# A change to a kernel

A Trainium2 kernel in raw Bass. Each change is traced through the code before it is run; then its result is given, and at the end why.

## The inputs

From the reference program:

~~~python
D_MODEL = 1024
BATCH = 1
SEQ = 256
DEPTH = 4
N_MIXERS = 3
CHUNK = 64
LN_EPS = 1e-5
RMS_EPS = 1e-6
L2_EPS = 1e-6
DN_ALPHA = (2 * DEPTH) ** 0.25
DN_BETA = (8 * DEPTH) ** -0.25
D_FF = ((8 * D_MODEL + 3 * 256 - 1) // (3 * 256)) * 256
GDN_DK = 128
GDN_DV = 128
GDN_HEADS = D_MODEL // GDN_DK
GDN_KEY = GDN_HEADS * GDN_DK
GDN_VAL = GDN_HEADS * GDN_DV
GDN_CONV = 4
GDN_QKV = 2 * GDN_KEY + GDN_VAL
GDN_IN = GDN_QKV + GDN_VAL + 2 * GDN_HEADS
HGRN_DK = 128
HGRN_HEADS = D_MODEL // HGRN_DK
HGRN_DV = D_MODEL // HGRN_HEADS
HGRN_IN = 4 * D_MODEL
GLA_HEADS = 4
GLA_KEY = D_MODEL // 2
GLA_DK = GLA_KEY // GLA_HEADS
GLA_VAL = D_MODEL
GLA_DV = GLA_VAL // GLA_HEADS
GLA_RANK = 16
GLA_TAU = 16.0
GLA_IN = 2 * GLA_KEY + 2 * GLA_VAL + GLA_RANK
N_GDN = (DEPTH + 2) // 3
N_HGRN = (DEPTH + 1) // 3
N_GLA = DEPTH // 3
F32 = jnp.float32
DEPTH_2 = 2
GROUP_WIDTH = D_MODEL // 4
HEAD_DIM = 64
N_HEADS_GROUP = GROUP_WIDTH // HEAD_DIM
D_MIX = 4 * GROUP_WIDTH
MOBA_TOPK = 3
def setup_inputs(seed=0):
    out = dict(first_inputs(seed))
    for name, value in second_inputs(seed + 1).items():
        if name != "x":
            out[name + "_2"] = value
    return out
def setup_inputs(seed=0):
    import zlib
    import numpy as np
    out = dict(_drawn_inputs(seed))
    spreads = {}
    factors = {'gdn_norm_w': 7.412,
     'hgrn_lb_logits': 8.0,
     'hgrn_norm_w': 8.0,
     'gla_b_gk': 6.282,
     'gla_norm_w': 8.0,
     'ssm_conv_b_2': 4.29,
     'ffn_conv_b_2': 3.595}
    for name, (base, spread) in spreads.items():
        noise = np.random.default_rng([zlib.crc32(name.encode()), seed]).standard_normal(out[name].shape)
        drawn = base * np.exp(spread * noise) if base else spread * noise
        out[name] = __import__('jax').numpy.asarray(drawn.astype(out[name].dtype))
    for name, factor in factors.items():
        out[name] = (out[name] * factor).astype(out[name].dtype)
    return out
~~~

## The kernel

This version passes the check below. Parts that the changes do not touch are left out, as marked.

~~~python
from contextlib import ExitStack
import numpy as np
import concourse.bass as bass
from concourse import mybir
F32 = mybir.dt.float32
F32R = mybir.dt.float32r
I32 = mybir.dt.int32
U32 = mybir.dt.uint32
ACT = mybir.ActivationFunctionType
ALU = mybir.AluOpType
AX = mybir.AxisListType
P = 128
T = 256
D = 1024
KT = D // P
DEPTH = 4
# ... lines 17 to 20 left out
RING = 6
HI = 3
EXTRA = HI
SLOT = 2048
HALF = 128
ALL = slice(0, T)
# ... lines 27 to 32 left out
CHUNK = 4 * P
# ... lines 34 to 56 left out
    def tick(self, *key):
        self._value()
        self.n += 1
        loop = self.book.loop
        if key:
            self.book.marks[(self.name,) + key] = (self.n, loop and loop.name)
        return self.sem, 1
    def name_also(self, *key):
        self.book.marks[(self.name,) + key] = (self.n, None)
    def at(self, *key, ago=0):
        n, name = self.book.marks[(self.name,) + key] if self.book.written else \
            self.book.marks.get((self.name,) + key, (1, None))
        if name is not None:
            stride = self.book.strides.get((name, self.name), 0)
            loop = self.book.loop
            if loop is not None and loop.name == name:
                return self.sem, (n - ago * stride) + loop.i * stride
            n += stride * (self.book.strides.get((name, "count"), 1) - 1)
        return self.sem, n
# ... lines 76 to 108 left out
    def release(self, signal, *key):
        self.book.marks[("free",) + self.where[key]] = signal.sem, signal.n
# ... lines 111 to 117 stand in the diff
        u = [(2048, 256, how, "v", 0) for how in ("tok0", "tok1")]
        u += [(2048 + 512, 256, how, "v", 1) for how in ("tok0", "tok1")]
        u += [(1024 + 256 * i, 256, "cm", "f", 2 * i) for i in range(4)]
        u += [(256 * i, 256, "cm", "qsilu", 2 * i) for i in range(4)]
        u += [(3072 + 256 * i, 256, "cm", "gate", 2 * i) for i in range(4)]
    elif kind == "gla":
# ... lines 124 to 126 left out
        u += [(256 * i, 256, "cm", "qscaled", 2 * i) for i in range(2)]
        u += [(512 + 256 * i, 256, "cm", "k", 2 * i) for i in range(2)]
        u += [(2048 + 256 * i, 256, "cm", "gate", 2 * i) for i in range(4)]
# ... lines 130 to 140 stand in the diff
PT_TILES = 9
R_MIXG, R_MIXB, R_FFNG, R_FFNB = 0, 32, 64, 96
R_RMSMIX, R_RMSFFN, R_LB, R_GDN, R_HGRN, R_GLA, R_BGK = 0, 16, 32, 64, 66, 67, 69
R_CONVB, R_SSMG, R_KVG, R_QG0, R_QG1, R_MOBAG, R_MLAG, R_HEADG, R_SSMD = 73, 81, 85, 87, 89, 91, 95, 99, 111
FFN_BIAS = (PT_FFN + 3) * P
def build(nc, A, out, book, layers=len(CHAIN)):
    book.restart()
    with ExitStack() as ctx:
# ... lines 149 to 159 left out
        ring = sb("ring", [P, RING, SLOT])
# ... lines 161 to 163 left out
        pj = sb("pj", [P, 32, T])
# ... lines 165 to 171 left out
        rows = sb("rows", [16, 6, T])
# ... lines 173 to 176 left out
        head = sb("head", [8, 8])
        lbs = sb("lbs", [P, 8, KT])
        hssm = sb("hssm", [4, 4])
# ... lines 180 to 201 left out
        at = mats[:, 8:16, :]
# ... lines 203 to 205 left out
        w_extra = over("w_extra", [P, SLOT], "pj", 16 * T)
        w_lo = over("w_lo", [P, RING, SLOT], "ring")
# ... lines 208 to 219 left out
        ct_t, yb_t = (a[:, :, :].rearrange("p (h c) n -> p h (c n)", c=2) for a in (ct, yb))
# ... lines 221 to 226 left out
        mlaw = flat(inv)[:, 2048:3328]
# ... lines 228 to 243 left out
        def ssm_decay(h):
            return dec[:, h, :] if h < 2 else flat(inv)[:, 3328 + TRI * (h - 2):3328 + TRI * (h - 1)]
# ... lines 246 to 273 left out
        w_loaded = [sem(f"w_loaded{i}") for i in range(RING)]
# ... lines 275 to 277 left out
        mla_loaded = sem("mla_loaded")
# ... lines 279 to 281 left out
        pool_setup, dve_setup, act_setup, pe_setup = map(signal, ("pool_setup", "dve_setup", "act_setup", "pe_setup"))
        pe_unit = signal("pe_unit")
        act_hi, dve_hi, dve_lo, pool_lo = map(signal, ("act_hi", "dve_hi", "dve_lo", "pool_lo"))
        act_proj, dve_conv = map(signal, ("act_proj", "dve_conv"))
        pe_gdn, act_gdn, dve_gdn, pool_gdn = map(signal, ("pe_gdn", "act_gdn", "dve_gdn", "pool_gdn"))
        pe_gla, act_gla, dve_gla, pool_gla = map(signal, ("pe_gla", "act_gla", "dve_gla", "pool_gla"))
        pe_four, act_four, dve_four, pool_four = map(signal, ("pe_four", "act_four", "dve_four", "pool_four"))
# ... lines 289 to 292 left out
        sizes, hi_by, low_share = [], [], []
        def unit_plan(size, engine, share):
# ... lines 295 to 304 stand in the diff
            for n in range(4):
                unit_plan(SLOT, "act" if turn and n == 0 else "dve", 8)
                hi_slot.append(EXTRA if turn and n == 0 else (n - turn) % HI)
# ... lines 308 to 314 left out
        for n, slot in enumerate(hi_slot):
# ... lines 316 to 320 left out
                    rank[what][n] = len(rank[what]) + 1
        def of_unit(sig, u, i=None):
# ... lines 323 to 328 stand in the diff
        def lo_done(u, i=None):
            return [(sig.sem, rank[what][u] if i is None else i * RING + rank[what][u])
                    for sig, what in ((dve_lo, "low"), (pool_lo, "pool")) if u in rank[what]]
# ... lines 332 to 336 left out
        def param_rows(tile, row, src, width=P, col=0):
            n = src.shape[0]
            PARAM_LOADS.append((stage[row:row + n, tile * P + col:tile * P + col + width], src))
        def tiles_of(ap):
            return ap.rearrange("a (t c) -> (a t) c", c=P)
        for l in range(2):
# ... lines 343 to 350 stand in the diff
            param_rows(PT_MISC, R_MOBAG, A["moba_qk_g_2"].rearrange("l a c -> (l a) c"), 64, 64 * half)
            d = A["ssm_d_2"].rearrange("l (a b) -> (l a) b", b=2)[:, half:half + 1].rearrange("r (b c) -> r b c", b=1)
            PARAM_LOADS.append((stage[R_SSMD:R_SSMD + 4, PT_MISC * P + 64 * half:PT_MISC * P + 64 * half + 64]
# ... lines 354 to 364 left out
        for dst, col, name in ((head, 0, "gdn_a_log"), (head, 2, "gdn_dt_bias"), (hssm, 0, "ssm_a_log_2"), (hssm, 2, "ssm_dt_bias_2")):
# ... lines 366 to 370 left out
        def _(pe):
            unit = fillers = 0
            def products(u, outs, tiles, width, moving, first=True, last=True, i=None, high_ready=None, low_ready=None):
# ... lines 374 to 377 left out
                pe.wait_ge(*hi_done(u, i))
# ... lines 379 to 396 left out
            def token_products(u, bank, t, k0, tiles, moving, c=0, width=CHUNK, first=True, last=True, i=None,
# ... lines 398 to 401 left out
                rows_of = slice(t * HALF, (t + 1) * HALF)
# ... lines 403 to 425 left out
            def half_after_norm(u, bank, t, norm, rows_banks=(None, None), left_came=False, before_last=None):
                if not left_came:
                    rows_to_channels(norm, t, 0, rows_banks[0])
                left = token_products(u, bank, t, 0, 4, (xh, xl), first=True, last=False,
# ... lines 430 to 440 left out
            def pair_after_norm(u, banks_, norm, keys, third):
# ... lines 442 to 445 left out
                for m, key in zip(half_after_norm(u, banks_[1], 1, norm, left_came=True), keys):
                    m.then_inc(*pe_unit.tick(*key))
            def token_pair(u, banks_, keys):
                for kh in range(2):
# ... lines 450 to 452 left out
                    m.then_inc(*pe_unit.tick(*keys[kh]))
            def rows_to_channels(n, t, c, bank=None):
                b = psum.claim(pe, "xT", n, t, c, bank=bank)
                pe.wait_ge(*((x_loaded, 16) if n < 0 else dve_norm.at("normed", n, t, c)))
                src = normed_rows(n)
# ... lines 458 to 468 left out
            def project(layer, kind, norm):
                nonlocal unit
                psum.next = 4
                for n, (c0, w, how, name, idx) in enumerate(units_in(kind)):
                    if how == "tok0":
# ... lines 474 to 481 left out
                        continue
# ... lines 483 to 488 stand in the diff
                                rows_to_channels(norm, t, c)
                        ready = all_rows(norm)
# ... lines 491 to 501 stand in the diff
                        params_to_columns()
                    if kind == "four":
# ... lines 504 to 519 left out
            def out_project(layer):
# ... lines 521 to 530 left out
                for c in range(2):
# ... lines 532 to 534 left out
                    m.then_inc(*pe_unit.tick("out", layer, c, 0))
                    unit += 1
                plain = CHAIN[layer][0] != "four"
                for t in range(2):
                    for c in range(2):
                        rows = (lambda: rows_to_channels(2 * layer, 0, 0, 4)) if plain and t and c else None
                        m = token_products(unit + c, psum.bank("out", layer, t, c), t, 4, 4, (xh, xl), first=False, before_last=rows,
                                           **ready(1, t, c))
                        m.then_inc(*(pe_unit.tick("out", layer, c, 1) if t else pe_norm.tick("out", layer, t, c)))
# ... lines 544 to 556 left out
            def last_downs(layer, ready, between=None):
                nonlocal unit
                early = layer >= DEPTH
                def rows_of(n, t, c):
# ... lines 561 to 607 left out
                    def run():
                        for t in range(2):
                            pe.wait_ge(*dve_ffn.at("hidden", layer, key, t))
                            for j in range(2):
                                m = nc.tensor.transpose(banks[6][:, j * T + t * HALF:j * T + (t + 1) * HALF],
                                                        hidt[:, t, j * P:(j + 1) * P], ident[:, :])
                        m.then_inc(*pe_ffn.tick("hidden T", layer, key))
# ... lines 615 to 833 left out
            def gla(layer, kind):
# ... lines 835 to 868 left out
                for g in range(4):
# ... lines 870 to 872 left out
                    for j in (2 * g, 2 * g + 1):
                        h, v0, v1 = j if kind == "hgrn" else j // 2, vb[:, 0, j * P:(j + 1) * P], vb[:, 1, j * P:(j + 1) * P]
                        c0, c1 = ((2 * (j % 2) + t) * HALF for t in range(2))
# ... lines 876 to 882 left out
            def four_ahead(layer, n):
                if n == 4:
                    b = psum.claim(pe, "c2", layer)
                    pe.wait_ge(*act_four.at("csq", layer))
# ... lines 887 to 894 left out
                    norm_sums(layer, 1)
                elif n == 7:
# ... lines 897 to 911 stand in the diff
                    b = psum.claim(pe, "mlaq", layer, g)
                    for j in range(2):
# ... lines 914 to 930 left out
            def rotated(layer, r):
                b = psum.claim(pe, "rot", layer, r)
                pe.wait_ge(*dve_four.at("roped in", layer, r))
                if r < 2:
                    nc.tensor.matmul(b[:, :], rot64[:, :], two(sq, r), start=True, stop=True)\
                        .then_inc(*pe_four.tick("rot", layer, r))
                else:
                    nc.tensor.matmul(b[0:96, :], rot96[0:96, 0:96], nsq(r)[0:96, :], start=True, stop=True)\
                        .then_inc(*pe_four.tick("rot", layer, r))
            def ssm_rows(layer):
                b = psum.claim(pe, "tok", layer)
                pe.wait_ge(*dve_four.at("rows", layer))
# ... lines 943 to 947 left out
                pe.wait_ge(*act_proj.at("xbc", layer, 1))
# ... lines 949 to 958 left out
            def four(layer):
# ... lines 960 to 1016 left out
                for m in (0, 1, 3, 2):
                    b = psum.claim(pe, "o2", layer, m)
                    pe.wait_ge(*act_four.at("o2", layer, m))
# ... lines 1020 to 1026 left out
            def norm_sums(layer, r):
                b = psum.claim(pe, "n2", layer, r)
                pe.wait_ge(*act_four.at("n2", layer, r))
# ... lines 1030 to 1034 left out
            pe.wait_ge(*pool_setup.at("identity"))
# ... lines 1036 to 1047 left out
        def _(sp):
            unit = 0
            def load(dst, src, i=None):
                nonlocal unit
                if unit >= RING:
                    sp.wait_ge(*of_unit(pe_unit, unit - RING, i))
                half = dst.shape[1] // 2
                for part in (slice(0, half), slice(half, 2 * half)):
                    sp.dma_start(dst[:, part], src[:, part]).then_inc(w_loaded[unit % RING], 16)
                unit += 1
# ... lines 1058 to 1063 stand in the diff
            def half_values(w, l, kh):
                src = w[l, kh * CHUNK:(kh + 1) * CHUNK, 420:2660].rearrange("(k p) (a n) -> p a k n", p=P, a=2)[:, :, :, 92:348]
                return ring[:, unit % RING, :].rearrange("p (k a n) -> p a k n", k=4, a=2), src
            def norm_rows(n):
# ... lines 1068 to 1070 left out
                for j, name in enumerate(names):
                    sp.dma_start(gain(n) if j == 0 else gb[:, 1, :], A[name][l:l + 1, :].to_broadcast([P, D])).then_inc(gb_loaded, 16)
            def small_loads():
                for dst, src in IN_LOADS:
                    sp.dma_start(dst, src, allow_slow_non_contiguous=True).then_inc(in_loaded, 16)
                sp.wait_ge(*pool_setup.at("stage"))
                for dst, src in PARAM_LOADS:
                    sp.dma_start(dst, src, allow_slow_non_contiguous=True).then_inc(param_loaded, 16)
            sp.dma_start(xt[:, :, :], A["x"][0].rearrange("(t p) n -> p t n", p=P)).then_inc(x_loaded, 16)
            for layer, (kind, l) in enumerate(CHAIN[:layers]):
                w_in, w_out = {"gdn": ("gdn_w_in", "gdn_w_out"), "hgrn": ("hgrn_w_in", "hgrn_w_out"),
                               "gla": ("gla_w_in", "gla_w_out"), "four": ("w_in_2", "w_out_2")}[kind]
                if kind == "gla":
                    sp.wait_ge(*pe_gdn.at("o", 0, 3))
                    sp.dma_start(wgk2, A["gla_w_gk2"][l, :, :]).then_inc(gk_loaded, 16)
                for n, (c0, width, how, name, _) in enumerate(units_in(kind)):
# ... lines 1087 to 1098 stand in the diff
                        small_loads()
                for n in range(4):
                    load(*half_columns(A[w_out], l, n % 2 * CHUNK, n // 2))
                f_in, f_out, fl = (A["ffn_w_in"], A["ffn_w_down"], layer) if layer < DEPTH else \
                    (A["ffn_w_in_2"], A["ffn_w_out_2"], l)
                F = F_TILES * P
                w_up = f_in[fl, :, :].rearrange("(k p) n -> p k n", p=P)
                w_down = f_out[fl, :, :].rearrange("(k p) n -> p k n", p=P)
                def ffn_load(what, s, i=None):
                    slot = ring[:, unit % RING, :]
# ... lines 1109 to 1111 left out
                    elif layer < DEPTH:
                        kh = what == "up"
                        src = f_in[fl, kh * CHUNK:(kh + 1) * CHUNK, :].rearrange("(k p) (g n) -> p g k n", p=P, g=2)
                        load(slot.rearrange("p (k g n) -> p g k n", k=4, g=2), src[:, :, :, bass.ds(step * 256, 256)], i)
                    else:
                        src = w_up[:, :, bass.ds(step * 256 + (F if what == "up" else 0), 256)]
# ... lines 1118 to 1124 left out
                sp.wait_ge(*mixer[0].at("o", layer, mixer[1]))
# ... lines 1126 to 1128 left out
                if layer < len(CHAIN) - 1:
                    sp.wait_ge(*dve_norm.at("normed", ffn_norm, 1, 1))
# ... lines 1131 to 1139 left out
            for t in range(2):
                for c in range(2):
                    cols_of = slice(c * CHUNK, (c + 1) * CHUNK)
                    sp.wait_ge(*dve_norm.at("residual", 2 * layers, t, c))
                    sp.dma_start(out[0, t * HALF:(t + 1) * HALF, cols_of], xt[:, t, cols_of]).then_inc(out_stored, 16)
            sp.wait_ge(out_stored, 16 * 4)
        @block.gpsimd
        def _(pool):
            g = nc.gpsimd
            def settled():
                pool.wait_ge(*pool_setup.now())
            def fill(ap, value):
                g.memset(ap, value).then_inc(*pool_setup.tick())
            def keep(ap, pattern, base, row, op=ALU.is_ge, fill_=0.0):
                settled()
                g.affine_select(out=ap, in_=ap, compare_op=op, fill=fill_, base=base, pattern=pattern,
                                channel_multiplier=row).then_inc(*pool_setup.tick())
            fill(ident[:, :], 0.0)
# ... lines 1158 to 1163 stand in the diff
                         (C_HALFPI, float(np.pi / 2)), (C_ONE, 1.0)):
                fill(const[:, c:c + 1], v)
# ... lines 1166 to 1190 left out
            g.memset(const[:, 7:8], 0.0).then_inc(*pool_setup.tick("constants"))
            unit = 0
            def split(count):
                nonlocal unit
                for _ in range(count):
                    if low_share[unit] < 8:
                        part = slice(sizes[unit] * low_share[unit] // 8, sizes[unit])
                        pool.wait_ge(*hi_done(unit))
                        g.tensor_tensor(w_lo[:, unit % RING, part], ring[:, unit % RING, part], high_part(unit)[:, part], ALU.subtract).then_inc(*pool_lo.tick())
# ... lines 1200 to 1207 left out
            for layer, (kind, _) in enumerate(CHAIN[:layers]):
# ... lines 1209 to 1214 left out
                pool.wait_ge(*act_gdn.at("decay", layer, 0))
# ... lines 1216 to 1225 left out
        def _(act):
            def run(sig, out_, in_, func, *key, **kw):
                nc.scalar.activation(out_, in_, func, **kw).then_inc(*sig.tick(*key))
# ... lines 1229 to 1237 left out
            def log1p_exp(sig, ap, in_, *key):
                run(sig, ap, in_, ACT.Abs)
                act.wait_ge(*sig.now())
                run(sig, ap, ap, ACT.Exp, scale=-1.0)
                act.wait_ge(*sig.now())
                run(sig, ap, ap, ACT.Ln, *key, bias=1.0)
# ... lines 1244 to 1249 left out
            def rows_high(n, t, c):
                act.wait_ge(*pe_norm.at("xT", n, t, c))
                run(act_norm, xh[:, 4 * c:4 * c + 4, t * HALF:(t + 1) * HALF],
                    psum.bank("xT", n, t, c)[:, :].rearrange("p (k n) -> p k n", k=4), ACT.Copy, "x hi", n, t, c)
            unit = 0
            def cast(count=1, i=None):
# ... lines 1256 to 1266 stand in the diff
                    s = act_proj
                    if n + HI < len(units_in(kind)):
# ... lines 1269 to 1271 left out
                    if how == "tok1":
                        act.wait_ge(*pe_unit.at("unit", layer, n))
# ... lines 1274 to 1287 left out
                    if name == "conv":
                        act.wait_ge(*dve_conv.at("conv", layer, idx // 2))
                        run(s, pj2(idx), pj2(idx), ACT.Silu, "conv", layer, idx // 2)
                        if n == N_QK:
# ... lines 1292 to 1308 stand in the diff
                        run(s, pj2(24 + idx), b[:, :], ACT.Silu, "gate", layer, idx)
                    elif name == "f":
                        run(s, pj2(8 + idx), b[:, :], ACT.Copy, "f", layer, idx)
# ... lines 1312 to 1316 left out
                    elif name == "gk":
                        run(s, rows[0:16, 4, :], b[0:16, 0:T], ACT.Copy, "gk", layer)
                    elif name == "qscaled":
# ... lines 1320 to 1336 stand in the diff
                    if kind == "gdn" and n == N_CONV + 3:
                        qk_rstds(layer, (6, 7))
                    if kind == "four":
# ... lines 1340 to 1347 left out
                act.wait_ge(*act_proj.now())
                if kind in ("hgrn", "gla"):
                    log_exp_tables()
            def four_ahead(layer, l, n):
                s = act_four
                def n_rstd(r):
                    act.wait_ge(*pe_four.at("n2", layer, r))
                    if r >= 3:
                        act.wait_ge(*(dve_four.at("cn", layer) if r == 3 else dve_four.at("roped in", layer, r - 4)))
                    rows_of = slice(0, P if r < 2 else 96)
                    rstd(s, stat[rows_of, r % 4, :], psum.bank("n2", layer, r)[rows_of, :], ("n2", layer, r), 1.0 / (64 if r < 2 else 96),
                         C_RMS_EPS, "rstd", layer, "n", r)
                if n == 3:
                    act.wait_ge(*act_proj.now())
# ... lines 1362 to 1369 left out
                elif n == 5:
                    act.wait_ge(*act_proj.now())
                    for r in range(2):
                        run(s, nsq(r), pj2(2 * r), ACT.Square, "n2", layer, r)
                    mla_copies(layer)
# ... lines 1375 to 1380 stand in the diff
                elif n == 8:
                    run(act_proj, pj2(16), pj2(16), ACT.Silu, "z", layer)
                    for c in range(4):
                        act.wait_ge(*dve_conv.at("conv", layer, c // 2))
                        run(act_proj, pj[:, 18 + c, :], pj[:, 18 + c, :], ACT.Silu, "xbc", layer, c // 2,
# ... lines 1386 to 1395 stand in the diff
                    act.wait_ge(*pe_four.at("mlaq", layer, g))
                    run(s, yb_t[0:96, 2 * g:2 * g + 2, :].rearrange("p a n -> p (a n)"),
                        psum.bank("mlaq", layer, g)[0:96, :], ACT.Copy, "mlaq", layer, g)
# ... lines 1399 to 1555 left out
            def gdn(layer, l):
# ... lines 1557 to 1581 left out
                def product(lv, g):
                    act.wait_ge(*pe_gdn.at("cx", layer, lv, g))
                    rows_of = slice(0 if lv < 6 else HALF2, HALF)
# ... lines 1585 to 1609 left out
            def gla_decays(layer, kind):
# ... lines 1611 to 1616 left out
                else:
                    for g in range(2):
                        act.wait_ge(*pe_gla.at("gk", layer, g))
                        b = psum.bank("gk", layer, g)
                        for j in range(2):
                            c = 2 * g + j
                            run(s, pj[:, 8 + c, :], b[:, j * T:(j + 1) * T], ACT.Identity, "gk", layer, g,
                                bias=par(PT_MISC * P + R_BGK + c))
# ... lines 1625 to 1668 left out
            def four(layer, l):
# ... lines 1670 to 1673 left out
                for n in range(8 + 4):
                    if n < 8:
# ... lines 1676 to 1683 left out
                        if n % 2 == 0:
                            h = n // 2
                            act.wait_ge(*dve_four.at("z", layer, h))
# ... lines 1687 to 1697 left out
                order = (0, 1, 3, 2)
                for m in order:
# ... lines 1700 to 1702 left out
                    else:
                        act.wait_ge(*dve_four.at("gated", layer))
                        run(s, two(sq, 3), oc4[:, 3, :], ACT.Square, "o2", layer, 3)
                def high(m):
                    act.wait_ge(*dve_four.at("mixed", layer, m))
                    run(s, two(xh, m), two(y, m), ACT.Copy, "mixed hi", layer, m)
                for n, m in enumerate(order):
# ... lines 1710 to 1713 left out
                    if n == 1:
                        high(order[0])
                        high(order[1])
                high(order[2])
                high(order[3])
            for t in range(2):
                for c in range(2):
                    rows_high(-1, t, c)
            cast(HI)
            act.wait_ge(*pool_setup.at("constants"))
            for layer, (kind, l) in enumerate(CHAIN[:layers]):
                mix, after = 2 * layer, 2 * layer + 1
                if kind == "four":
                    if layer == DEPTH:
# ... lines 1728 to 1744 left out
        def _(dve):
# ... lines 1746 to 1748 left out
            def ts(sig, out_, a, s1, op0, s2=None, op1=None, *key):
                if op1 is None:
                    v.tensor_scalar(out_, a, s1, None, op0).then_inc(*sig.tick(*key))
                else:
                    v.tensor_scalar(out_, a, s1, s2, op0, op1).then_inc(*sig.tick(*key))
# ... lines 1754 to 1759 left out
            def conv(sig, dsts, srcs, weights, taps, key, biases=None, interleaved=None):
# ... lines 1761 to 1765 left out
                for back in range(1, taps):
                    dve.wait_ge(*sig.now())
                    for n, (d, s) in enumerate(zip(dsts, srcs)):
                        k = key if back == taps - 1 else ()
                        stt(sig, d[:, back:T], s[:, 0:T - back], weights(n, taps - 1 - back), d[:, back:T],
                            ALU.mult, ALU.add, *k)
            unit = 0
            def split(count=1, i=None):
# ... lines 1774 to 1779 stand in the diff
                        if slot_before[u] is not None:
                            dve.wait_ge(*of_unit(pe_unit, slot_before[u], i))
                        v.tensor_copy(high[:, 0:n], w[:, 0:n]).then_inc(*dve_hi.tick())
                    dve.wait_ge(*hi_done(u, i))
                    v.tensor_tensor(w_lo[:, u % RING, 0:share], w[:, 0:share], high[:, 0:share], ALU.subtract).then_inc(*dve_lo.tick())
                unit += count
            def hidden_parts(par_, *key):
                high, low, src = flat(hid_hi[:, par_]), flat(hid_lo[:, par_]), flat(hid[:, par_])
                dve.wait_ge(*dve_ffn.now())
                v.tensor_copy(high, src).then_inc(*dve_ffn.tick())
                dve.wait_ge(*dve_ffn.now())
                tt(dve_ffn, low, src, high, ALU.subtract, "hidden lo", *key)
            def setup():
                s = dve_setup
                dve.wait_ge(*pool_setup.at("constants"))
# ... lines 1795 to 1802 left out
            def angles(j):
                s = dve_setup
                turn = sq[:, 0:4, :]
# ... lines 1806 to 1827 left out
            def project(layer, kind, l):
                for n, (c0, w, how, name, idx) in enumerate(units_in(kind)):
# ... lines 1830 to 1853 left out
                    dve.wait_ge(*pe_unit.at("unit", layer, n))
# ... lines 1855 to 1860 left out
            def four_ahead(layer, l, n):
# ... lines 1862 to 1866 left out
                def roped_in(r):
                    n, q, o = pair(r)
                    dve.wait_ge(*act_four.at("rstd", layer, "n", r))
                    g = PT_MISC * P + (R_MOBAG + 2 * l + r if r < 2 else R_MLAG + 2 * l + (r - 2) // 2)
                    stt(s, o, q, params[0:n, g:g + 1], stat[0:n, r % 4, :], ALU.mult, ALU.mult, "roped in", layer, r)
                def rope(r):
                    n, q, o = pair(r)
                    c = 1 if r < 2 else 3
                    sin = trig[0:n, c:c + 1, :].to_broadcast([n, 2, T])
                    dve.wait_ge(*pe_four.at("rot", layer, r))
                    half = oc4[0:n, r % 4, :].rearrange("p (a n) -> p a n", a=2)
                    dve.wait_ge(*s.now())
                    tt(s, half, psum.bank("rot", layer, r)[0:n, :].rearrange("p (a n) -> p a n", a=2), sin, ALU.mult)
                    psum.release(s, "rot", layer, r)
                    dve.wait_ge(*s.now())
# ... lines 1882 to 1887 stand in the diff
                        stat[0:64, 3, 0:T], ALU.mult, ALU.mult)
                    dve.wait_ge(*act_four.at("c rstd", layer, 1))
                    stt(s, pj[:, 8, :], pj[:, 8, :], par(PT_MISC * P + R_KVG + l), stat[:, 3, T:2 * T], ALU.mult, ALU.mult,
                        "cn", layer)
                elif n == 6:
                    roped_in(0)
                    roped_in(1)
# ... lines 1895 to 1906 stand in the diff
                    dve.wait_ge(*s.now())
# ... lines 1908 to 1916 stand in the diff
                dve.wait_ge(*pe_four.at("tok", layer))
                v.tensor_copy(cols[:, 0:4, 0:4], psum.bank("tok", layer)[:, 0:32].rearrange("p (a h) -> p a h", a=4)[:, :, 0:4])\
# ... lines 1919 to 1937 left out
            def residual(n, key, scale, t, c):
                if key[0] == "out":
                    dve.wait_ge(*(pe_norm.at("out", key[1], t, c) if t == 0 else pe_unit.at("out", key[1], c, 1)))
                    where = "out", key[1], t, c
                else:
                    dve.wait_ge(*(pe_norm.at("down", key[1], t, c) if (t, c) != (1, 1) else pe_unit.at("down", key[1], "last")))
# ... lines 1944 to 2313 left out
            def four(layer, l):
# ... lines 2315 to 2370 left out
                order = (0, 1, 3, 2)
# ... lines 2372 to 2421 left out
def write(nc, arrays, book, layers=len(CHAIN)):
    A = {n: nc.dram_tensor(f"in_{n}_dram", a.shape, mybir.dt.from_np(a.dtype), kind="ExternalInput").ap()
# ... lines 2424 to 2437 left out
~~~

## The check

Each version is built for the chip and then run in the instruction-level simulator with its race detector on. The run must end, and the outputs must be finite and agree with the reference within bounds. A version can fail by a data race, a semaphore race, a deadlock, NaN or inf, wrong values, a read of memory that it has not written, or a refusal by the build. The simulator fills memory that was never written with NaN and refuses most reads of bytes that still belong to an earlier tile.

## Change 1, to the kernel above

~~~diff
--- before.py
+++ after.py
@@ -111,7 +111,7 @@
 N_QK, N_CONV = 8, 12
 def units_in(kind):
     if kind == "gdn":
-        u = [(4096, 16, "pair8", "ba", 0)]
+        u = [(4096, 40, "pair8", "ba", 0)]
         u += [(256 * i, 256, "cm", "conv", 2 * i) for i in range(12)]
         u += [(3072 + 256 * i, 256, "cm", "gate", 2 * i) for i in range(4)]
     elif kind == "hgrn":
@@ -130,11 +130,10 @@
     else:
         mla, sb, ssm = 768, 1120, 1888
         u = [(512, 256, how, "vv", 0) for how in ("tok0", "tok1")]
-        u += [(mla, 192, "cq", "cq", 0), (mla + 192, 160, "ckv", "ckv", 0)]
+        u += [(mla, 256, "cm", "cq", 0), (mla + 256, 100, "rest", "ckv", 0)]
         u += [(0, 256, "cm", "plain", 0), (256, 256, "cm", "plain", 2)]
         u += [(ssm, 256, "cm", "z", 0)]
         u += [(ssm + 256 + 256 * i, 256, "cm", "xbc", 2 * i) for i in range(2)]
-        u += [(ssm + 768, 4, "row4", "dt", 0)]
         u += [(sb, 256, "cm", "plain", 10), (sb + 256, 256, "cm", "plain", 12)]
     return u
 PT_LN, PT_CONV, PT_MISC, PT_SSM, PT_FFN = 0, 1, 3, 4, 5
@@ -295,10 +294,12 @@
             sizes.append(size)
             hi_by.append(engine)
             low_share.append(share)
-        order, hi_slot, turn = [], [], 0
+        order, hi_slot, turn, sparse = [], [], 0, set()
         for layer, (kind, _) in enumerate(CHAIN[:layers]):
             n_in, first = len(units_in(kind)), len(sizes)
             for n, (_, w, *_) in enumerate(units_in(kind)):
+                if w == 40:
+                    sparse.add(len(sizes))
                 unit_plan(KT * w, "act" if n < HI or kind == "four" else "dve", 2 if n >= (HI if layer else RING - 1) and kind == "gdn" else 8)
                 hi_slot.append((n - 1 - turn) % HI if n else EXTRA)
             turn = kind != "four"
@@ -323,6 +324,10 @@
             return sig.sem, u + 1 if i is None else i * RING + (u + 1)
         def high_part(u):
             return w_extra[:, 0:SLOT] if hi_slot[u] == EXTRA else w_hi[:, hi_slot[u], 0:SLOT]
+        def taken(ap, u):
+            if u not in sparse:
+                return ap[:, 0:sizes[u]]
+            return ap[:, 0:sizes[u]].rearrange("p (k a n) -> p k a n", k=KT, a=5)[:, :, 0:5:4, :]
         def hi_done(u, i=None):
             n = rank[hi_by[u]][u]
             return (act_hi if hi_by[u] == "act" else dve_hi).sem, n if i is None else i * RING + n
@@ -343,8 +348,10 @@
             param_rows(PT_CONV + l, 0, tiles_of(A["gdn_conv_w"][l]))
         for row, name in ((R_LB, "hgrn_lb_logits"),
                           (R_GDN, "gdn_norm_w"), (R_HGRN, "hgrn_norm_w"), (R_GLA, "gla_norm_w"), (R_BGK, "gla_b_gk"),
-                          (R_CONVB, "ssm_conv_b_2"), (R_SSMG, "ssm_norm_g_2"), (R_KVG, "mla_kv_norm_g_2")):
+                          (R_CONVB, "ssm_conv_b_2"), (R_SSMG, "ssm_norm_g_2")):
             param_rows(PT_MISC, row, tiles_of(A[name]))
+        for half in range(2):
+            param_rows(PT_MISC, R_KVG, A["mla_kv_norm_g_2"][:, 64 * (1 - half):64 * (2 - half)], 64, 64 * half)
         param_rows(PT_MISC, R_QG0, A["mla_q_norm_g_2"][:, 0:P])
         param_rows(PT_MISC, R_QG1, A["mla_q_norm_g_2"][:, P:P + 64], 64)
         for half in range(2):
@@ -483,6 +490,8 @@
                     if how == "tok1":
                         continue
                     ready = {}
+                    if n == 0 and layer == 0:
+                        pe.wait_ge(*pool_setup.at("gaps"))
                     if n == 0:
                         for t in range(2):
                             for c in range(2):
@@ -491,11 +500,10 @@
                     b = psum.claim(pe, "proj", layer, n)
                     left, right = b[:, 0:T], b[:, T:2 * T]
                     outs = {"cm": [(left, 0, P, ALL), (right, P, P, ALL)],
-                            "pair8": [(b[0:8, 0:T], 0, 8, ALL), (b[0:8, T:2 * T], 8, 8, ALL)],
+                            "pair8": [(b[0:40, 0:T], 0, 40, ALL)],
                             "row16": [(b[0:16, 0:T], 0, 16, ALL)],
-                            "row4": [(b[0:4, 0:T], 0, 4, ALL)],
-                            "cq": [(left, 0, P, ALL), (b[0:64, T:2 * T], P, 64, ALL)],
-                            "ckv": [(left, 0, P, ALL), (b[0:96, T:2 * T], 64, 96, ALL)]}[how]
+                            "rest": [(b[0:100, 0:T], 0, 100, ALL)],
+                            }[how]
                     products(unit, outs, KT, w, (xh, xl), **ready).then_inc(*pe_unit.tick("unit", layer, n))
                     unit += 1
                     if layer == 0 and n == 2:
@@ -897,15 +905,12 @@
                     for r in range(2, 6):
                         norm_sums(layer, r)
                 elif n == 8:
-                    rotated(layer, 0)
-                    rotated(layer, 1)
+                    for r in range(6):
+                        rotated(layer, r)
                 elif n == 9:
-                    for r in range(2, 6):
-                        rotated(layer, r)
-                elif n == 10:
                     ssm_rows(layer)
             def mla_products(layer):
-                pe.wait_ge(mla_loaded, 48 * (layer - DEPTH + 1))
+                pe.wait_ge(mla_loaded, 64 * (layer - DEPTH + 1))
                 pe.wait_ge(*dve_four.at("cn", layer))
                 cq0, cq1, ckv = pj[:, 6, :], pj[0:64, 7, :], pj[:, 8, :]
                 for g in range(2):
@@ -1058,6 +1063,19 @@
             def columns(w, l, c0, width):
                 src = w[l, :, c0:c0 + width].rearrange("(k p) n -> p k n", p=P)
                 return ring[:, unit % RING, 0:KT * width].rearrange("p (k n) -> p k n", k=KT), src
+            def load_rest(w, l, c0):
+                nonlocal unit
+                sp.wait_ge(*of_unit(pe_unit, unit - RING))
+                dst = ring[:, unit % RING, 0:KT * 100].rearrange("p (k n) -> p k n", k=KT)
+                rows_of = w[l, :, :].rearrange("(k p) n -> p k n", p=P)
+                sp.dma_start(dst[:, :, 0:96], rows_of[:, :, c0:c0 + 96]).then_inc(w_loaded[unit % RING], 16)
+                sp.dma_start(dst[:, :, 96:100], rows_of[:, :, 2656:2660]).then_inc(w_loaded[unit % RING], 16)
+                unit += 1
+            def two_by_eight(w, l, c0):
+                src = w[l, :, c0:c0 + 16].rearrange("(k p) (a n) -> p a k n", p=P, a=2)
+                rows_of = ring[:, unit % RING, 0:KT * 40].rearrange("p (k n) -> p k n", k=KT)
+                spread_out = rows_of.rearrange("p k (a n) -> p a k n", a=5)[:, 0:5:4, :, :]
+                return spread_out, src
             def half_columns(w, l, c0, kh):
                 src = w[l, kh * CHUNK:(kh + 1) * CHUNK, c0:c0 + CHUNK].rearrange("(k p) n -> p k n", p=P)
                 return ring[:, unit % RING, :].rearrange("p (k n) -> p k n", k=4), src
@@ -1087,12 +1105,17 @@
                     if kind == "four" and n == 4:
                         sp.wait_ge(*(dve_gdn.at("mixed", layer - 1, 3) if layer == DEPTH else pe_four.at("o", layer - 1, 2)))
                         for dst, src in ((mlaw[:, 0:384], A["mla_w_uq_2"][l, 0:P, :]), (mlaw[0:64, 384:768], A["mla_w_uq_2"][l, P:P + 64, :]),
-                                         (mlaw[:, 768:1280], A["mla_w_ukv_2"][l, :, :])):
+                                         (mlaw[64:128, 768:1280], A["mla_w_ukv_2"][l, 0:64, :]),
+                                         (mlaw[0:64, 768:1280], A["mla_w_ukv_2"][l, 64:128, :])):
                             sp.dma_start(dst, src).then_inc(mla_loaded, 16)
                     if name == "vv":
                         load(*half_values(A[w_in], l, how == "tok1"))
                     elif how in ("tok0", "tok1"):
                         load(*half_columns(A[w_in], l, c0, how == "tok1"))
+                    elif how == "rest":
+                        load_rest(A[w_in], l, c0)
+                    elif how == "pair8":
+                        load(*two_by_eight(A[w_in], l, c0))
                     else:
                         load(*columns(A[w_in], l, c0, width))
                     if layer == 0 and n == HI:
@@ -1158,6 +1181,9 @@
             settled()
             g.affine_select(out=ident[:, :], in_=ident[:, :], compare_op=ALU.not_equal, fill=1.0, base=0,
                             pattern=[[-1, P]], channel_multiplier=1).then_inc(*pool_setup.tick("identity"))
+            for slot in (w_extra[:, 0:KT * 40], w_lo[:, 0, 0:KT * 40]):
+                gaps = slot.rearrange("p (k n) -> p k n", k=KT)[:, :, 8:32]
+                g.memset(gaps.bitcast(F32), 0.0).then_inc(*pool_setup.tick("gaps"))
             g.memset(stage[:, 0:PT_TILES * P], 0.0).then_inc(*pool_setup.tick("stage"))
             fill(ones[:, :], 1.0)
             for c, v in ((C_LN_EPS, 1e-5), (C_RMS_EPS, 1e-6), (C_QSCALE, -0.5 * float(np.log(128.0))),
@@ -1256,11 +1282,10 @@
                 nonlocal unit
                 for u in order[unit:unit + count]:
                     if hi_by[u] == "act":
-                        n = sizes[u]
                         act.wait_ge(*loaded(u, i))
                         if slot_before[u] is not None:
                             act.wait_ge(*of_unit(pe_unit, slot_before[u], i))
-                        nc.scalar.activation(high_part(u)[:, 0:n], ring[:, u % RING, 0:n], ACT.Copy).then_inc(*act_hi.tick())
+                        nc.scalar.activation(taken(high_part(u), u), taken(ring[:, u % RING, :], u), ACT.Copy).then_inc(*act_hi.tick())
                 unit += count
             def project(layer, kind, l):
                 for n, (c0, w, how, name, idx) in enumerate(units_in(kind)):
@@ -1292,17 +1317,14 @@
                             act.wait_ge(*s.now())
                             qk_squares(layer)
                         continue
-                    if kind == "four" and n == 11:
-                        for h in range(4):
-                            act.wait_ge(*dve_four.at("difference", layer, h))
-                            run(act_four, ssm_decay(h), ssm_decay(h), ACT.Exp, "decay", layer, h)
                     if kind == "gdn" and n == N_CONV + 3:
                         act.wait_ge(*s.now())
                         log_exp_tables()
                         qk_rstds(layer, range(6))
                     act.wait_ge(*pe_unit.at("unit", layer, n))
                     if name == "ba":
-                        run(s, rows[0:8, 2:4, :].rearrange("p a n -> p (a n)"), b[0:8, :], ACT.Copy, "ba", layer)
+                        run(s, rows[0:8, 2, :], b[0:8, 0:T], ACT.Copy)
+                        run(s, rows[0:8, 3, :], b[32:40, 0:T], ACT.Copy, "ba", layer)
                     elif name == "gate" and kind == "gdn" and idx >= 4:
                         run(s, pj2(24 + idx), b[:, :], ACT.Copy, "gate in", layer, idx)
                     elif name == "gate":
@@ -1320,17 +1342,17 @@
                         run(s, pj2(idx), b[:, :], ACT.Copy, "q", layer, idx, scale=128.0 ** -0.5)
                     elif name == "k":
                         run(s, pj2(4 + idx), b[:, :], ACT.Copy, "k", layer, idx)
-                    elif name == "dt":
-                        run(s, rows[0:4, 2, :], b[0:4, 0:T], ACT.Copy, "dt", layer)
                     elif name == "plain":
                         run(s, pj2(idx), b[:, :], ACT.Copy, "plain", layer, idx)
                     elif name == "cq":
                         run(s, pj[:, 6, :], b[:, 0:T], ACT.Copy)
-                        run(s, pj[0:64, 7, :], b[0:64, T:2 * T], ACT.Copy, "cq", layer)
+                        run(s, pj[0:64, 7, :], b[0:64, T:2 * T], ACT.Copy)
+                        run(s, pj[64:P, 8, :], b[64:P, T:2 * T], ACT.Copy, "cq", layer)
                     elif name == "ckv":
-                        run(s, pj[:, 8, :], b[:, 0:T], ACT.Copy)
-                        run(s, yb_t[64:96, 4:8, :], b[64:96, T:2 * T].rearrange("p (a n) -> p a n", a=1).to_broadcast([32, 4, T]),
+                        run(s, pj[0:64, 8, :], b[0:64, 0:T], ACT.Copy)
+                        run(s, yb_t[64:96, 4:8, :], b[64:96, 0:T].rearrange("p (a n) -> p a n", a=1).to_broadcast([32, 4, T]),
                             ACT.Copy, "ckv", layer)
+                        run(s, rows[0:4, 2, :], b[96:100, 0:T], ACT.Copy, "dt", layer)
                     elif name == "z":
                         run(s, pj2(16), b[:, :], ACT.Copy, "z in", layer)
                     psum.release(s, *key)
@@ -1375,6 +1397,9 @@
                 elif n == 6:
                     n_rstd(0)
                     n_rstd(1)
+                    act.wait_ge(*dve_four.at("dt + bias", layer))
+                    log1p_exp(s, rows[0:4, 3, :], rows[0:4, 2, :], "log1p dt", layer)
+                    run(s, head[0:4, 6:7], hssm[0:4, l:l + 1], ACT.Exp, "a", layer)
                 elif n == 7:
                     for r in range(2, 6):
                         n_rstd(r)
@@ -1386,10 +1411,10 @@
                             bias=par(PT_MISC * P + R_CONVB + l * 4 + c))
                     act.wait_ge(*act_proj.now())
                     log_exp_tables()
-                elif n == 9:
-                    act.wait_ge(*dve_four.at("dt + bias", layer))
-                    log1p_exp(s, rows[0:4, 3, :], rows[0:4, 2, :], "log1p dt", layer)
-                    run(s, head[0:4, 6:7], hssm[0:4, l:l + 1], ACT.Exp, "a", layer)
+                elif n == 10:
+                    for h in range(4):
+                        act.wait_ge(*dve_four.at("difference", layer, h))
+                        run(s, ssm_decay(h), ssm_decay(h), ACT.Exp, "decay", layer, h)
             def mla_copies(layer):
                 s = act_four
                 for g in range(2):
@@ -1774,6 +1799,11 @@
                 nonlocal unit
                 for u in order[unit:unit + count]:
                     n, share = sizes[u], sizes[u] * low_share[u] // 8
+                    if u in sparse:
+                        dve.wait_ge(*hi_done(u, i))
+                        v.tensor_tensor(taken(w_lo[:, u % RING, :], u), taken(ring[:, u % RING, :], u), taken(high_part(u), u),
+                                        ALU.subtract).then_inc(*dve_lo.tick())
+                        continue
                     w, high = ring[:, u % RING, :], high_part(u)
                     if hi_by[u] == "dve":
                         dve.wait_ge(*loaded(u, i))
@@ -1882,6 +1912,8 @@
                     dve.wait_ge(*pool_four.at("cos", layer, r))
                     tt(s, q, o, oc4[0:n, r % 4, :], ALU.add, "roped", layer, r)
                 if n == 4:
+                    dve.wait_ge(*act_proj.at("dt", layer))
+                    ts(s, rows[0:4, 2, :], rows[0:4, 2, :], hssm[0:4, 2 + l:3 + l], ALU.add, None, None, "dt + bias", layer)
                     dve.wait_ge(*act_four.at("c rstd", layer, 0))
                     stt(s, pj[:, 6, :], pj[:, 6, :], par(PT_MISC * P + R_QG0 + l), stat[:, 3, 0:T], ALU.mult, ALU.mult)
                     stt(s, pj[0:64, 7, :], pj[0:64, 7, :], params[0:64, PT_MISC * P + R_QG1 + l:PT_MISC * P + R_QG1 + l + 1],
@@ -1895,12 +1927,6 @@
                 elif n == 7:
                     for r in range(2, 6):
                         roped_in(r)
-                elif n == 8:
-                    rope(0)
-                    rope(1)
-                elif n == 9:
-                    dve.wait_ge(*act_proj.at("dt", layer))
-                    ts(s, rows[0:4, 2, :], rows[0:4, 2, :], hssm[0:4, 2 + l:3 + l], ALU.add, None, None, "dt + bias", layer)
                     dve.wait_ge(*act_four.at("log1p dt", layer))
                     stt(s, rows[0:4, 1, :], rows[0:4, 2, :], 0.0, rows[0:4, 3, :], ALU.max, ALU.add)
                     dve.wait_ge(*act_four.at("a", layer))
@@ -1908,9 +1934,10 @@
                     ts(s, rows[0:4, 2, :], rows[0:4, 1, :], head[0:4, 6:7], ALU.mult, -1.0, ALU.mult)
                     dve.wait_ge(*s.now())
                     scan(s, rows[0:4, 0, :], rows[0:4, 2, :], "rows", layer)
-                    for r in range(2, 6):
+                elif n == 8:
+                    for r in range(6):
                         rope(r)
-                elif n == 10:
+                elif n == 9:
                     ssm_differences(layer)
             def ssm_differences(layer):
                 s = dve_four
~~~

### Trace

1. The diff, in order.
 - `units_in("gdn")`: unit 0 goes from 16 to 40 columns.
 - `units_in("four")`: "cq" becomes 256 wide, "ckv" becomes 100 wide ("rest"), and the "dt" unit goes. 12 units become 11.
 - `sparse` and `taken`: the gdn unit 0 is cast and split on 2×8 of each 40 columns.
 - `R_KVG` rows are loaded in two swapped halves.
 - PE waits for "gaps". `outs` gets "pair8" as `b[0:40]` and "rest" as `b[0:100]`.
 - PE `four_ahead`: six rotations at n 8, `ssm_rows` at 9. `mla_loaded` is waited at 64.
 - SP: `load_rest`, `two_by_eight`, four mla loads.
 - Pool: two memsets of gaps in `w_extra` and `w_lo` slot 0.
 - ACT: `cast` through `taken`; "ba", "cq", "ckv", "dt" copies; log1p to n 6; decay to n 10.
 - DVE: the sparse branch of `split`; "dt + bias" at 4, rows at 7, ropes at 8, differences at 9.

2. gdn columns. GDN_IN = 4112, so `c0:c0 + 16` is 4096..4111. `two_by_eight` views the slot as a=5 groups of 8 and takes `0:5:4`, groups 0 and 4, giving [P,2,8,8]. The source is [P,2,8,8]. `load` has `half = 2 // 2 = 1`, so two DMAs move one group each and add 32 to `w_loaded`. Group 4 starts at column 32, so products land on PSUM rows 0..7 and 32..39. ACT reads `b[0:8, 0:T]` and `b[32:40, 0:T]`; both start on a quadrant boundary, and the "ba" mark sits on the second copy. This closes.

3. Are the gap columns 8..31 defined when PE reads 40 stationary columns? Layer 0, unit 0: `hi_slot` is EXTRA, ring slot 0. The memsets cover `[:, :, 8:32]` of 8×40 = 320 elements in both. `w_lo` lies over `ring`, so the second memset also defines the ring bytes. The DMA and the split write only groups 0 and 4, which are disjoint bytes. PE waits `pool_setup.at("gaps")`; the mark is overwritten by the second tick, so the wait covers both memsets.

4. Who owns those gaps at layer 3? `w_extra` was last filled by layer 2's FFN unit 1 (size SLOT = 2048), a cast that PE waited for with `hi_done`. The ring slot last held an earlier unit of the stream. The FFN halves before layer 3 are full slots by `slot.rearrange("p (k g n) ...", k=4, g=2)`, 4·2·256 = 2048. The bytes are finite, and a gap column of the stationary operand reaches only PSUM rows 8..31, which no copy reads. This closes for values and for ordering: `load` waits for unit − RING, and PE passed the earlier writers.

5. Counts for the sparse unit. n = 0 gives `hi_by` "act" and share 8, so it has a rank in "low" and none in "pool". ACT ticks `act_hi` once. DVE waits `hi_done`, which follows ACT's `loaded` wait, then ticks `dve_lo` once before `continue`. Pool skips it. One tick per rank holds.

6. Is the sparse operand legal? It has three free dims: k step 40, a step 32, n step 1. The Trainium skill's SBUF page gives an operand as a start address with step/count pairs in a 4-D layout, partitions from dim 0; here dim 0 is P. The skill's page on DVE operands names `s3s3d3_tt` as three 3-D patterns; three free dims fit if the partition is not counted, as it has its own `num_active_channels`. The memset goes through `bitcast(F32)` at equal width. Whether the builder wants every F32R operand byte written as F32R is something the Trainium skill does not say.

7. Column map of "four". 768..1023 is loaded as "cm": left is cq 0..127, right rows 0..63 are cq 128..191, right rows 64..127 are ckv 0..63. "rest" loads 1024..1119 and 2656..2659: rows 0..63 are ckv 64..127, rows 64..95 the 32 rope rows, rows 96..99 dt (1888 + 768 = 2656). ACT writes `pj[64:P, 8]` from right 64..127 and `pj[0:64, 8]` from rows 0..63, so the ckv halves are swapped.

8. Do the users follow the swap? Gains: half 0 takes source columns 64..128 into column 0; half 1 takes 0..64 into column 64, matching. Up-projection: `mlaw[64:128]` takes rows 0..63 and `mlaw[0:64]` rows 64..127, matching. The sum of squares over all partitions is unchanged by order. The squares come in `n == 3` after `act_proj.now()`, past both writes. Four DMAs give 64 per layer, which is the new wait: 64 and 128.

9. Load counts. `load_rest` does two DMAs of 16, the same 32 as `load`, and waits for unit − RING first. 8·100 = 800 elements fit in 2048. Both DMAs share one semaphore, but a use wants the full sum. Whether `param_loaded` counts the list length is in left-out lines; there are more entries than before.

10. The dt chain. ACT writes `rows[0:4, 2]` from `b[96:100]` at unit 3, start partition 96, then releases the bank on the last tick. DVE n 4 waits "dt" and adds the bias. ACT n 6 waits "dt + bias", writes rows 3 and head. DVE n 7 waits "log1p dt", writes rows 1, waits "a" and `s.now()`, writes rows 2, waits again, scans into rows 0. PE n 9 waits "rows". Each producer step comes before its consumer, and DVE n 4 needs nothing from ACT n 6. No cycle.

11. Could six rotations at n 8 lock up? PE waits "roped in" r, issued by DVE at n 6 and 7. DVE n 7 for r = 4, 5 needs ACT `n_rstd`, which waits "roped in" 0 and 1 from n 6. `rope(r)` releases in the order of claims, so a bank reused among the six is released by a lower r. `oc4[r % 4]` is reused by rope(4) after `s.now()` covers rope(0). A bank held by unit 8 is released by DVE's conv, whose place relative to `four_ahead(8)` is left out. No printed cycle.

12. Decay. PE n 9 produces "tok" after "rows", and goes on after "xbc" 1 from ACT n 8; DVE n 9 makes the differences; ACT n 10 takes the exponent. Units run 0..10, so n = 10 exists. `ssm_decay` begins at 3328, where `mlaw` ends, so there is no overlap. The call site of ACT's `four_ahead` is left out.

13. High slots with 11 units. Layer 4 (turn true): units 8, 9, 10 get 0, 1, 2 and output unit 0 gets 0. Layer 5 (turn false): unit 10 gets (10−1)%3 = 0 and output unit 0 also 0, an immediate reuse. With 12 units, layer 4's unit 11 had (11−2)%3 = 0 before output slot 0, the same form. `slot_before` makes the caster wait for PE to finish unit 10, and unit 10's low part precedes it in `order`. This closes on those waits.

14. Removed work: the "dt" unit, `row4`, and its ACT branch go together; the "dt" mark is kept on the new copy. No printed wait names a lost mark.

15. Weighing: no certain fault appears. The riskiest new access is PE's read of the gap columns, closed at layer 0 by `pe.wait_ge(*pool_setup.at("gaps"))` and at layer 3 by the earlier full-slot writes. What remains is a builder rule on F32R bytes and the left-out call sites. The forecast is a pass.

Verdict before the run: it passes the check (chance of passing: 77 in 100).

### Result

The version passed the check. It also gave the right result on a Trainium2 chip.

## Why change 1 passed

A near version read memory that it had not written, or went out of bounds:

~~~text
RuntimeError: Attempt to read data for sbuf tensor ring (id: 6) accessed memory that's potentially conflicting with
  - w_lo_52 (line 154, 
~~~

From that version to this one:

~~~diff
--- before.py
+++ after.py
@@ -295,8 +295,10 @@
             hi_by.append(engine)
             low_share.append(share)
-        order, hi_slot, turn = [], [], 0
+        order, hi_slot, turn, sparse = [], [], 0, set()
         for layer, (kind, _) in enumerate(CHAIN[:layers]):
             n_in, first = len(units_in(kind)), len(sizes)
             for n, (_, w, *_) in enumerate(units_in(kind)):
+                if w == 40:
+                    sparse.add(len(sizes))
                 unit_plan(KT * w, "act" if n < HI or kind == "four" else "dve", 2 if n >= (HI if layer else RING - 1) and kind == "gdn" else 8)
                 hi_slot.append((n - 1 - turn) % HI if n else EXTRA)
@@ -323,4 +325,8 @@
         def high_part(u):
             return w_extra[:, 0:SLOT] if hi_slot[u] == EXTRA else w_hi[:, hi_slot[u], 0:SLOT]
+        def taken(ap, u):
+            if u not in sparse:
+                return ap[:, 0:sizes[u]]
+            return ap[:, 0:sizes[u]].rearrange("p (k a n) -> p k a n", k=KT, a=5)[:, :, 0:5:4, :]
         def hi_done(u, i=None):
             n = rank[hi_by[u]][u]
@@ -485,4 +491,6 @@
                         continue
                     ready = {}
+                    if n == 0 and layer == 0:
+                        pe.wait_ge(*pool_setup.at("gaps"))
                     if n == 0:
                         for t in range(2):
@@ -1174,6 +1182,7 @@
             g.affine_select(out=ident[:, :], in_=ident[:, :], compare_op=ALU.not_equal, fill=1.0, base=0,
                             pattern=[[-1, P]], channel_multiplier=1).then_inc(*pool_setup.tick("identity"))
-            gaps = ring[:, 0, 0:KT * 40].rearrange("p (k n) -> p k n", k=KT)[:, :, 8:32]
-            g.memset(gaps, 0.0).then_inc(*pool_setup.tick("gaps"))
+            for slot in (w_extra[:, 0:KT * 40], w_lo[:, 0, 0:KT * 40]):
+                gaps = slot.rearrange("p (k n) -> p k n", k=KT)[:, :, 8:32]
+                g.memset(gaps.bitcast(F32), 0.0).then_inc(*pool_setup.tick("gaps"))
             g.memset(stage[:, 0:PT_TILES * P], 0.0).then_inc(*pool_setup.tick("stage"))
             fill(ones[:, :], 1.0)
@@ -1274,9 +1283,8 @@
                 for u in order[unit:unit + count]:
                     if hi_by[u] == "act":
-                        n = sizes[u]
                         act.wait_ge(*loaded(u, i))
                         if slot_before[u] is not None:
                             act.wait_ge(*of_unit(pe_unit, slot_before[u], i))
-                        nc.scalar.activation(high_part(u)[:, 0:n], ring[:, u % RING, 0:n], ACT.Copy).then_inc(*act_hi.tick())
+                        nc.scalar.activation(taken(high_part(u), u), taken(ring[:, u % RING, :], u), ACT.Copy).then_inc(*act_hi.tick())
                 unit += count
             def project(layer, kind, l):
@@ -1737,5 +1745,4 @@
                 for c in range(2):
                     rows_high(-1, t, c)
-            act.wait_ge(*pool_setup.at("gaps"))
             cast(HI)
             act.wait_ge(*pool_setup.at("constants"))
@@ -1793,4 +1800,9 @@
                 for u in order[unit:unit + count]:
                     n, share = sizes[u], sizes[u] * low_share[u] // 8
+                    if u in sparse:
+                        dve.wait_ge(*hi_done(u, i))
+                        v.tensor_tensor(taken(w_lo[:, u % RING, :], u), taken(ring[:, u % RING, :], u), taken(high_part(u), u),
+                                        ALU.subtract).then_inc(*dve_lo.tick())
+                        continue
                     w, high = ring[:, u % RING, :], high_part(u)
                     if hi_by[u] == "dve":
~~~

The risk is who owns gap columns 8..31 of the 40-column unit, since `w_lo` lies over `ring` and the load fills only groups 0 and 4.

In the near version the cast read `ring[:, u % RING, 0:n]` and the split read `w[:, 0:share]`, with n = share = 320, gaps included. The gaps were zeroed once, as `ring`. At layer 3 the unit is loaded again. The slot's gaps then still hold an earlier unit's low parts, written as `w_lo`, and the DMA does not rewrite them. A `ring` read of them matches the message, which names a read of `ring` against `w_lo_52`. The message prints neither the instruction nor the layer, so the layer 3 cast is the likely one.

This version reads and splits through `taken`, whose `[:, :, 0:5:4, :]` leaves the gaps out. Only PE reads them, as `w_lo` and as the high part. At layer 0 the two memsets, under those names, and PE's "gaps" wait supply them. At layer 3 earlier full-size units do. The products reach only PSUM rows 8..31, which no printed copy reads.

The rule, that the simulator refuses most reads of bytes written as one tensor and read as another, comes from the message and the check's text. The chip run was right.

The trace in hindsight. The forecast was right. Steps 3, 4 and 15 chose the right bytes, but no step weighed that `taken` keeps `ring` reads off the gaps, the point on which the near version failed.

Step 3 is false: "the second memset also defines the ring bytes". The memset leaves them owned by `w_lo`; a `ring` read would be refused.

Step 4 tests finiteness and order, not ownership. The remaining numbers recount: 320 elements, 32 per load, 64 for `mla_loaded`, high slots 0, 1, 2 then 0.

Step 12 is incomplete: `ssm_decay` lies in `inv` from 3328 on only for h of 2 and 3; for h of 0 and 1 it returns `dec`.

Steps 4, 5 and 8 to 12 rest partly on left-out lines. The pass settles for the checker the F32R doubt of step 6, the `param_loaded` count and the call sites.

To carry over. When a load becomes sparse in a slot that two overlaid tensors share, check for each reader of the gap bytes under which tensor's name they were last written, on the first use and again when the slot is reused.
